# A change to a kernel

A Trainium2 kernel in raw Bass. Each change is traced through the code before it is run; then its result is given, and at the end why.

## The inputs

From the reference program:

~~~python
D_MODEL = 1024
BATCH = 1
SEQ = 256
DEPTH = 1
EPS = 1e-5
NEG_INF = -1e30
A_HEADS = 8
A_HEAD_DIM = 64
A_WIDTH = A_HEADS * A_HEAD_DIM
A_PATTERNS = ((128, 1), (512, 4), (2048, 16))
A_QBLOCK = 64
B_HEADS = 8
B_NOPE = 64
B_ROPE = 32
B_V = 64
B_WIDTH = B_HEADS * B_V
Q_LORA = 256
KV_LORA = 128
ROPE_THETA = 10000.0
B_QBLOCK = 128
OFF_QA = 0
OFF_KA = OFF_QA + A_WIDTH
OFF_VA = OFF_KA + A_WIDTH
OFF_CQ = OFF_VA + A_WIDTH
OFF_CKV = OFF_CQ + Q_LORA
OFF_KR = OFF_CKV + KV_LORA
OFF_GA = OFF_KR + B_ROPE
OFF_GB = OFF_GA + D_MODEL
IN_COLS = OFF_GB + D_MODEL
N_EXPERTS = 32
TOP_K = 4
D_EXPERT = D_MODEL
SWIGLU_LIMIT = 7.0
SWIGLU_ALPHA = 1.702
MOE_BLOCK = 256
kernel_name = "hybrid_dilated_mla_moe_encoder"
_drawn_inputs = setup_inputs
def setup_inputs(seed: int = 0) -> dict:
    key = jax.random.key(seed)
    ks = jax.random.split(key, 20)
    n = jax.random.normal
    f = jnp.float32
    return {
        "x": n(ks[0], (BATCH, SEQ, D_MODEL), f),
        "norm1_g": 1.0 + 0.02 * n(ks[1], (DEPTH, D_MODEL), f),
        "w_in": n(ks[2], (DEPTH, D_MODEL, IN_COLS), f) * D_MODEL ** -0.5,
        "q_a_norm_g": 1.0 + 0.02 * n(ks[3], (DEPTH, Q_LORA), f),
        "kv_a_norm_g": 1.0 + 0.02 * n(ks[4], (DEPTH, KV_LORA), f),
        "w_uq": n(ks[5], (DEPTH, Q_LORA, B_HEADS, B_NOPE + B_ROPE), f) * Q_LORA ** -0.5,
        "w_uk": n(ks[6], (DEPTH, KV_LORA, B_HEADS, B_NOPE), f) * KV_LORA ** -0.5,
        "w_uv": n(ks[7], (DEPTH, KV_LORA, B_HEADS, B_V), f) * KV_LORA ** -0.5,
        "w_a_out": n(ks[8], (DEPTH, A_WIDTH, D_MODEL), f) * A_WIDTH ** -0.5,
        "w_b_out": n(ks[9], (DEPTH, B_WIDTH, D_MODEL), f) * B_WIDTH ** -0.5,
        "w_o": n(ks[10], (DEPTH, D_MODEL, D_MODEL), f) * D_MODEL ** -0.5,
        "norm2_g": 1.0 + 0.02 * n(ks[11], (DEPTH, D_MODEL), f),
        "w_router": n(ks[12], (DEPTH, D_MODEL, N_EXPERTS), f) * D_MODEL ** -0.5,
        "b_router": 0.01 * n(ks[13], (DEPTH, N_EXPERTS), f),
        "w_gate_up": n(ks[14], (DEPTH, N_EXPERTS, D_MODEL, 2 * D_EXPERT), f) * D_MODEL ** -0.5,
        "b_gate_up": 0.02 * n(ks[15], (DEPTH, N_EXPERTS, 2 * D_EXPERT), f),
        "w_down": n(ks[16], (DEPTH, N_EXPERTS, D_EXPERT, D_MODEL), f) * D_EXPERT ** -0.5,
        "b_down": 0.02 * n(ks[17], (DEPTH, N_EXPERTS, D_MODEL), f),
        "final_g": 1.0 + 0.02 * n(ks[18], (D_MODEL,), f),
    }
def setup_inputs(seed=0):
    import zlib
    import numpy as np
    out = dict(_drawn_inputs(seed))
    spreads = {}
    factors = {'q_a_norm_g': 8.0,
     'kv_a_norm_g': 5.21,
     'b_gate_up': 5.153,
     'b_down': 24.136,
     'final_g': 24.584,
     'norm2_g': 3.252,
     'b_router': 4.075}
    for name, (base, spread) in spreads.items():
        noise = np.random.default_rng([zlib.crc32(name.encode()), seed]).standard_normal(out[name].shape)
        drawn = base * np.exp(spread * noise) if base else spread * noise
        out[name] = __import__('jax').numpy.asarray(drawn.astype(out[name].dtype))
    for name, factor in factors.items():
        out[name] = (out[name] * factor).astype(out[name].dtype)
    return out
~~~

## The kernel

This version passes the check below. Parts that the changes do not touch are left out, as marked.

~~~python
import math
from contextlib import ExitStack
import numpy as np
import concourse.bass as bass
from concourse import mybir
F32 = mybir.dt.float32
I32 = mybir.dt.int32
ALU = mybir.AluOpType
ACT = mybir.ActivationFunctionType
AX_X = mybir.AxisListType.X
P = 128
D = 1024
SEQ = 256
TT = SEQ // P
KT = D // P
# ... lines 16 to 19 left out
NOPE, ROPE = 64, 32
# ... lines 21 to 26 left out
SCALE_B = QK_B ** -0.5
# ... lines 28 to 30 left out
E = 32
TOP = 4
F = D
LIMIT, ALPHA = 7.0, 1.702
CAP = 64
ROUNDS = SEQ // CAP
BANK = 512
SLOT = 2048
RING = 24
LATE = 16
COLS = 20
FRONT = [("latent", 2), ("qk", 4), ("v", 2), ("uq", 1), ("uk", 1), ("uv", 1), ("gates", 8), ("out", 4), ("wo", 4)]
# ... lines 43 to 45 left out
N_FRONT = sum(n for _, n in FRONT)
UP_SLOTS = KT
DOWN_SLOTS = KT // 2
PER_EXPERT = UP_SLOTS + DOWN_SLOTS
PAIR = RING // PER_EXPERT
SPAN = 4
TURNS = E // PAIR
UNROLL = 2 * PAIR
def constants():
    p = np.arange(P)
    ident = np.eye(P)
# ... lines 57 to 61 left out
    slot = np.arange(CAP)
    slots = np.tile(slot, (P, 1))
    before = (p[:, None] < p[None, :]).astype(np.float32)
# ... lines 65 to 72 left out
    at, place = 0, {}
# ... lines 74 to 86 left out
    for half in range(2):
# ... lines 88 to 96 left out
    at = 0
# ... lines 98 to 106 left out
def build(nc, x, x_cols, norm2_g, w_router, b_router, b_gate_up, b_down, final_g,
# ... lines 108 to 111 left out
    with ExitStack() as ctx:
        def sb(name, shape, dt=F32):
            return ctx.enter_context(nc.sbuf_tensor(name, shape, dt))
        def sem(name):
            return ctx.enter_context(nc.semaphore(name))
        ring = sb("ring", [P, RING, SLOT])
# ... lines 118 to 120 left out
        sums = sb("sums", [P, 16])
# ... lines 122 to 171 left out
        gate_c, up_c = (held(2048 + n * BANK, BANK) for n in range(2))
        sig, y_e = (held(4096 + n * BANK, BANK) for n in range(2))
        actT, act_v = gate_c, up_c
# ... lines 175 to 186 left out
        gf = flat[:, PER_EXPERT * SLOT:PER_EXPERT * SLOT + D]
        final = shaped(flat[:, (PER_EXPERT + 1) * SLOT:(PER_EXPERT + 2) * SLOT], TT, D)
# ... lines 189 to 191 left out
        ident = cst("ident")
        cos2 = cst("cos").rearrange("p (t n) -> p t n", t=TT)
        sin2 = cst("sin").rearrange("p (t n) -> p t n", t=TT)
        slots, before, ones, fold = (cst(n) for n in ("slots", "before", "ones", "fold"))
        ps = ctx.enter_context(nc.psum_tensor("ps", [P, 8, BANK], F32))
        GATE, UP, Y, MIX, SUM = 0, 1, 2, 3, 4
# ... lines 198 to 202 left out
        loaded = [sem(f"slot_loaded{s}") for s in range(RING)]
        grouped = [sem(f"group_loaded{g}") for g in range(RING // SPAN)]
        freed = sem("ring_freed")
        squares, power, ms = sem("squares"), sem("power"), sem("mean_squares")
# ... lines 207 to 230 left out
        pick_ready, gated_ready, gathered, gathered_low, xT_ready, xT_high = (sem(n) for n in ("pick_ready", "gated_ready", "gathered", "gathered_low", "xT_ready", "xT_high"))
        gT_done, gT_ready, up_done, clamped, sig_ready = (sem(n) for n in ("gatedT_done", "gatedT_ready", "up_done", "clamped", "sig_ready"))
        act_ready, actT_done, actT_ready, y_ready = (sem(n) for n in ("act_ready", "actT_done", "actT_ready", "y_ready"))
        first_banks = sem("first_banks_done")
        clamped2, raised, scattered = sem("clamped_up"), sem("raised"), sem("scattered")
        v_loaded, v_pick, v_gathered, v_xT, v_gTd, v_gT = (sem("over_" + n) for n in (
            "loaded", "pick", "gathered", "xT", "gatedT_done", "gatedT"))
# ... lines 238 to 244 stand in the diff
        down_rows = down_units.rearrange("s p n -> p s n")
        front_rows = front_slots.rearrange("s p n -> p s n")
        def slot(n, *shape):
            return shaped(ring[:, n % LATE, 0:int(np.prod(shape))], *shape)
        def front_loads(at):
            return len(range(at, N_FRONT, LATE)) if at < LATE else 0
        def through(name):
# ... lines 252 to 256 left out
        def fine(turn, at):
            return turn in (0, 1, TURNS - 1)
        block = ctx.enter_context(nc.Block())
        @block.sync
        def _(sp):
            widths = {"latent": 4 * LATENT, "uq": 2 * HEADS * QK_B, "uk": HEADS * NOPE, "uv": HEADS * HD}
            front = []
            for name, count in FRONT:
                w = widths.get(name, SLOT)
                for n in range(FIRST[name], FIRST[name] + count):
                    front.append((ring[:, n % LATE, 0:w], front_rows[:, n, 0:w]))
# ... lines 268 to 274 left out
            sp.dma_start(dst[:, 2 * LATENT:], src[:, 2 * LATENT:]).then_inc(loaded[0], 16)
# ... lines 276 to 279 left out
            for n, (dst, src) in enumerate(front):
                if n == 0:
                    continue
                if n >= LATE:
                    sp.wait_ge(freed, n - LATE + 1)
                sp.dma_start(dst, src).then_inc(loaded[n % LATE], 16)
# ... lines 286 to 292 left out
            def unit(i, g):
                u, j = divmod(g, PER_EXPERT // SPAN)
                if j < UP_SLOTS // SPAN:
                    return up_rows[:, bass.ds(i * (PAIR * UP_SLOTS // SPAN) + (u * UP_SLOTS // SPAN + j), 1), :]
                return down_rows[:, bass.ds(i * (PAIR * DOWN_SLOTS // SPAN) + (u * DOWN_SLOTS // SPAN + j - UP_SLOTS // SPAN), 1), :]
            def expert_load(i, at):
                g, part = divmod(at, SPAN)
                sp.dma_start(ring[:, at:at + 1, :], unit(i, g)[:, :, part * SLOT:(part + 1) * SLOT]).then_inc(loaded[at], 16)
            def after_front(ats):
                for at in ats:
                    sp.wait_ge(freed, max(range(at, N_FRONT, LATE)) + 1)
# ... lines 304 to 323 left out
            def group_load(i, g):
                sp.wait_ge(freed, i * RING + (N_FRONT - RING + SPAN * (g + 1)))
                sp.dma_start(ring[:, SPAN * g:SPAN * (g + 1), :], unit(i, g)).then_inc(grouped[g], 16)
            def fine_load(i, at):
                sp.wait_ge(freed, i * RING + (N_FRONT - RING + at + 1))
                expert_load(i, at)
            for at in range(RING):
                fine_load(1, at)
# ... lines 332 to 339 stand in the diff
            sp.wait_ge(over_ready, 1)
            any_over = sp.value_load(over[0:1, ROUNDS * E:ROUNDS * E + 1])
            with sp.If(any_over > 0):
                done = sp.alloc_register("over_done_sp")
                sp.reg_mov(done, 0)
                with sp.Fori(1, ROUNDS) as r:
                    with sp.Fori(0, E) as e:
                        need = sp.value_load(over[0:1, bass.ds(r * E + e, 1)])
                        with sp.If(need > 0):
                            k = sp.snap(done)
                            row, low = sp.snap(e * (UP_SLOTS // SPAN)), sp.snap(e * (DOWN_SLOTS // SPAN))
                            sp.reg_add(done, done, 1)
                            sp.wait_ge(scattered, k + 1)
                            for j in range(UP_SLOTS // SPAN):
                                sp.dma_start(ring[:, SPAN * j:SPAN * (j + 1), :], up_rows[:, bass.ds(row + j, 1), :]).then_inc(v_loaded, 16)
                            for j in range(DOWN_SLOTS // SPAN):
                                at = UP_SLOTS + SPAN * j
# ... lines 357 to 363 stand in the diff
            pool.memset(all_ones, 1.0).then_inc(ones_set, 1)
            pool.wait_ge(zeroed, 1)
            for t in range(TT):
                pool.wait_ge(ms, t + 1)
                pool.tensor_tensor(sums[:, 2 + t:3 + t], sums[:, 2 + t:3 + t], eps[:, 0:1], ALU.pow).then_inc(power, 1)
            pool.wait_ge(ms, 3)
            pool.tensor_tensor(sums[:, 8:12], sums[:, 8:12], eps[:, 0:4], ALU.pow).then_inc(power, 1)
            steps = 0
            def turn(rows, a, b, heads):
                nonlocal steps
                half = ROPE // 2
# ... lines 375 to 378 left out
                pool.tensor_tensor(a, rows, c, ALU.mult).then_inc(pool_step, 1)
                pool.tensor_tensor(b, rows, s, ALU.mult).then_inc(pool_step, 1)
                steps += 2
                pool.wait_ge(pool_step, steps)
                if heads:
                    pool.tensor_tensor(rows[:, :, :, 0:half], a[:, :, :, 0:half], b[:, :, :, half:ROPE], ALU.add)
                    return pool.tensor_tensor(rows[:, :, :, half:ROPE], a[:, :, :, half:ROPE], b[:, :, :, 0:half], ALU.add)
                pool.tensor_tensor(rows[:, :, 0:half], a[:, :, 0:half], b[:, :, half:ROPE], ALU.add)
                return pool.tensor_tensor(rows[:, :, half:ROPE], a[:, :, half:ROPE], b[:, :, 0:half], ALU.add)
# ... lines 388 to 394 left out
            for k in range(HEADS):
                if k >= 2:
                    pool.wait_ge(max_ready, k - 1)
                pool.tensor_scalar(bias_a[:, k % 2, :], dist, -2.0 ** (-8.0 * (k + 1) / HEADS), None, ALU.mult).then_inc(pool_step, 1)
                steps += 1
                pool.wait_ge(pool_step, steps)
                pool.tensor_tensor(bias_a[:, k % 2, :], bias_a[:, k % 2, :], log_count, ALU.add).then_inc(biased, 1)
# ... lines 402 to 404 left out
            pool.memset(y_e, 0.0).then_inc(cleared, 1)
# ... lines 406 to 408 left out
            for n in range(2 * TT):
                t = n % TT
                pool.wait_ge(ms, 4 + n)
                pool.tensor_tensor(sums[:, 2 + t:3 + t], sums[:, 2 + t:3 + t], eps[:, 0:1], ALU.pow).then_inc(power, 1)
# ... lines 413 to 415 left out
        def _(act):
            act.wait_ge(zeroed, 1)
            act.activation(warm[:, 0:1], eps[:, 0:1], ACT.Square)
            for t in range(TT):
                act.wait_ge(s_x[t], 16)
                act.activation(squared[:, t, 0:BANK], xrow[:, t, 0:BANK], ACT.Square, scale=D ** -0.5,
                               accum_out=sums[:, 12 + 2 * t:13 + 2 * t]).then_inc(squares, 1)
            for t in range(TT):
                act.wait_ge(freed, through("latent"))
                act.activation(cn[:, t, 0:Q_RANK], ps[:, 4 + t, 0:Q_RANK], ACT.Square, accum_out=sums[:, 4 + t:5 + t])
                act.activation(cn[:, t, Q_RANK:], ps[:, 4 + t, Q_RANK:Q_RANK + KV_RANK], ACT.Square,
                               accum_out=sums[:, 6 + t:7 + t]).then_inc(lat_sq, 1)
            act.wait_ge(freed, through("qk"))
# ... lines 429 to 431 left out
            def exps(k):
                act.wait_ge(max_ready, k + 1)
                for t in range(TT):
                    src, scale = (probs[:, k % 2, t, :], 1.0) if k < HEADS else (ps[:, k % 2, t * SEQ:(t + 1) * SEQ], SCALE_B)
# ... lines 436 to 438 left out
            def take_probsT(k):
                act.wait_ge(pT_ps, k + 1)
                act.activation(probsT[:, k % 2], ps[:, 2 + k % 2, :].rearrange("p (a b) -> p a b", a=TT), ACT.Copy).then_inc(pT_ready, 1)
            exps(0)
            exps(1)
            act.wait_ge(freed, through("v"))
# ... lines 445 to 447 left out
            for p in range(HEADS // 2):
# ... lines 449 to 453 left out
                if p < 2:
                    act.wait_ge(*((uq_half, 1), (freed, through("uq")))[p])
                    act.activation(qb[:, p, 0:5 * QK_B], ps[:, 6, 0:5 * QK_B], ACT.Copy)
                    act.activation(qb[:, p, 5 * QK_B:], ps[:, 7, 0:3 * QK_B], ACT.Copy).then_inc(qb_ready, 1)
                else:
                    act.wait_ge(freed, through(("uk", "uv")[p - 2]))
# ... lines 460 to 465 left out
            for p in range(HEADS // 2):
                act.wait_ge(bT_ps, 2 * p + 1)
                act.activation(qTb[0:QK_B, 2 * p:2 * p + 2, :], ps[0:QK_B, 4 + (2 * p + 2) % 4, :].rearrange("p (a b) -> p a b", a=2),
                               ACT.Copy).then_inc(bq_ready, 1)
# ... lines 470 to 477 left out
            for q in range(4):
                act.dma_start(up_bias[q * E:(q + 1) * E, :], b_gate_up[0][:, q * BANK:(q + 1) * BANK]).then_inc(s_bias, 16)
            act.dma_start(g2, norm2_g[0:1, :].to_broadcast([P, D])).then_inc(s_bias, 16)
            act.wait_ge(cleared, 1)
            for n in range(2):
                act.dma_start(y_e[n * CAP:n * CAP + E, :], b_down[0][:, n * BANK:(n + 1) * BANK]).then_inc(down_bias_in, 16)
            for n in range(4):
                act.wait_ge(gz_ready, 8)
                act.activation(gateT[:, n:2 * KT:4, :], gateT[:, n:2 * KT:4, :], ACT.Sigmoid).then_inc(gates_on, 1)
            def x2_square(t, n):
                act.wait_ge(x2_ready, (1, 2, 3, 5)[2 * t + n])
                act.activation(scrap[:, t, n * BANK:(n + 1) * BANK], xrow[:, t, n * BANK:(n + 1) * BANK], ACT.Square, scale=D ** -0.5,
                               accum_out=sums[:, 4 + 2 * t + n:5 + 2 * t + n]).then_inc(x2_sq, 1)
            def open_sums(t, n):
                return act.activation(ps[:, SUM + 2 * t + n, :], xrow[:, t, n * BANK:(n + 1) * BANK], ACT.Copy)
# ... lines 493 to 495 left out
            act.activation(x2T[:, 4:8, 0:P], ps[:, 1, :].rearrange("p (a b) -> p a b", a=4), ACT.Copy).then_inc(x2T_a, 1)
# ... lines 497 to 504 left out
            for t in range(TT):
                act.wait_ge(top_ready, t + 1)
                last = act.activation(expo[:, t, :], logits[:, t, 0:E], ACT.Exp, bias=sums[:, 12 + t:13 + t])
            last.then_inc(expo_ready, 1)
            act.activation(warm[:, 1:2], eps[:, 0:1], ACT.Sigmoid)
            def take_gatedT(b, bank=MIX):
                return act.activation(gatedT[:, b].rearrange("p a b -> p (a b)"), ps[:, bank, 0:TT * P], ACT.Copy)
            def take_xT(pair, high, bank=UP):
                return act.activation(homes(pair, high).rearrange("p u k s -> p k u s"),
                                      ps[:, bank, :].rearrange("p (k u s) -> p k u s", k=4, u=2), ACT.Copy)
            act.wait_ge(gathered_low, 1)
# ... lines 516 to 526 stand in the diff
                        act.wait_ge(gathered, e + 2)
                        take_xT(u // PAIR + 1, u % PAIR).then_inc(xT_ready, 1)
                    act.wait_ge(freed, i * (UNROLL * PER_EXPERT) + (N_FRONT + (u + 1) * PER_EXPERT))
                    act.activation(y_e, ps[:, Y, :], ACT.Copy).then_inc(y_ready, 1)
            with act.Fori(0, E // UNROLL - 1) as i:
                experts(i)
            experts(E // UNROLL - 1)
            act.wait_ge(over_ready, 1)
            any_over = act.value_load(over[0:1, ROUNDS * E:ROUNDS * E + 1])
            with act.If(any_over > 0):
                done = act.alloc_register("over_done_act")
                act.reg_mov(done, 0)
                with act.Fori(1, ROUNDS) as r:
                    with act.Fori(0, E) as e:
                        need = act.value_load(over[0:1, bass.ds(r * E + e, 1)])
                        with act.If(need > 0):
                            k = act.snap(done)
                            act.wait_ge(v_gathered, k + 1)
                            act.activation(xT_over, ps[:, MIX, :].rearrange("p (k s) -> p k s", k=KT), ACT.Copy).then_inc(v_xT, 1)
                            act.wait_ge(v_gTd, k + 1)
                            take_gatedT(0).then_inc(v_gT, 1)
                            act.wait_ge(v_cl, k + 1)
                            act.activation(sig, gate_c, ACT.Sigmoid, scale=ALPHA).then_inc(v_sig, 1)
                            act.wait_ge(v_yd, k + 1)
                            act.activation(y_e, ps[:, Y, :], ACT.Copy).then_inc(v_y, 1)
                            act.wait_ge(scattered, k + 2)
                            act.reg_add(done, done, 1)
                        act.nop()
                act.nop()
            for t in range(TT):
                for n in range(2):
# ... lines 558 to 567 stand in the diff
            step = [0]
            def step_wait():
                dve.wait_ge(dve_step, step[0])
            def stepped(ins):
                ins.then_inc(dve_step, 1)
                step[0] += 1
            for k in range(KT):
                if k in (0, 2, 4):
                    dve.wait_ge(s_xT[k // 2], 16)
                dve.tensor_scalar(hT[:, k, :], hT[:, k, :], g1[:, k:k + 1], None, ALU.mult).then_inc(hT_ready, 1)
            dve.wait_ge(s_ident, 16)
            for t in range(TT):
                dve.wait_ge(s_x[t], 16)
                stepped(dve.tensor_tensor_reduce(squared[:, t, BANK:D], xrow[:, t, BANK:D], xrow[:, t, BANK:D], 1.0 / D, 0.0,
                                                 ALU.mult, ALU.add, sums[:, 13 + 2 * t:14 + 2 * t]))
                step_wait()
                dve.wait_ge(squares, t + 1)
                dve.scalar_tensor_tensor(out=sums[:, 2 + t:3 + t], in0=sums[:, 12 + 2 * t:13 + 2 * t], scalar=EPS,
                                         in1=sums[:, 13 + 2 * t:14 + 2 * t], op0=ALU.add, op1=ALU.add).then_inc(ms, 1)
            for t in range(TT):
                dve.wait_ge(power, t + 1)
                dve.tensor_scalar(diag[:, t, :], ident, sums[:, 2 + t:3 + t], None, ALU.mult).then_inc(diag_ready, 1)
            dve.wait_ge(row_ready, 1)
            for j in range(4):
                dve.wait_ge(*((hT_read, 1), (freed, 1), (hT_read, 2), (freed, 2))[j])
                dve.tensor_tensor(hT[:, 2 * j:2 * j + 2, :], hT[:, 2 * j:2 * j + 2, :], ps[:, 6, 0:SEQ].unsqueeze(1).to_broadcast([P, 2, SEQ]),
                                  ALU.mult).then_inc(hT_normed, 1)
            dve.wait_ge(lat_sq, TT)
            stepped(dve.tensor_tensor(sums[:, 12:14], sums[:, 2:4], sums[:, 2:4], ALU.mult))
            step_wait()
            dve.scalar_tensor_tensor(out=sums[:, 8:10], in0=sums[:, 4:6], scalar=1.0 / Q_RANK, in1=sums[:, 12:14], op0=ALU.mult, op1=ALU.mult)
            stepped(dve.scalar_tensor_tensor(out=sums[:, 10:12], in0=sums[:, 6:8], scalar=1.0 / KV_RANK, in1=sums[:, 12:14], op0=ALU.mult, op1=ALU.mult))
            step_wait()
            dve.tensor_scalar(sums[:, 8:12], sums[:, 8:12], EPS, None, ALU.add).then_inc(ms, 1)
# ... lines 602 to 604 left out
            dve.wait_ge(power, 3)
# ... lines 606 to 612 left out
            dve.wait_ge(freed, through("qk"))
# ... lines 614 to 619 left out
            dve.tensor_scalar(cT[:, 2, :], ps[:, 5, 0:SEQ], gkv, None, ALU.mult).then_inc(cT_ready, 1)
            def maxes(k):
# ... lines 622 to 634 left out
                dve.tensor_scalar(soft[:, b, 0:2], soft[:, b, 6:8], -1.0 if k < HEADS else -SCALE_B, None, ALU.mult).then_inc(max_ready, 1)
# ... lines 636 to 646 left out
            def take_gates(g):
                dve.wait_ge(freed, FIRST["gates"] + g + 1)
# ... lines 649 to 666 left out
            dve.tensor_tensor(router_w, router_w, g2_col.unsqueeze(2).to_broadcast([P, KT, E]), ALU.mult).then_inc(router_ready, 1)
# ... lines 668 to 676 left out
            for d in range(KT):
# ... lines 678 to 682 left out
                dve.tensor_tensor(gateT[:, d, :], gateT[:, d, :], gateT[:, KT + d, :], ALU.add).then_inc(merged, 1)
# ... lines 684 to 687 left out
            def residual(t, n, part=slice(0, BANK)):
                dve.wait_ge(*((wo_done, 1), (wo_done, 1), (wo_done, 2), (freed, through("wo")))[2 * t + n])
                a, z = n * BANK + part.start, n * BANK + part.stop
                dve.tensor_tensor(xrow[:, t, a:z], xrow[:, t, a:z], ps[:, SUM + 2 * t + n, part], ALU.add).then_inc(x2_ready, 1)
# ... lines 692 to 694 left out
            def take_last_x2T(part):
                dve.wait_ge(x2T_ps, 4 + part)
                dve.tensor_copy(x2T[:, 4 + 2 * part:6 + 2 * part, P:2 * P],
                                ps[:, (MIX, UP)[part], 0:2 * P].rearrange("p (a b) -> p a b", a=2)).then_inc(x2T_v, 1)
# ... lines 699 to 701 left out
            def choose(t):
                dve.wait_ge(power, 4 + t)
# ... lines 704 to 710 left out
                dve.tensor_scalar(sums[:, 12 + t:13 + t], best[:, t, 0:1], -1.0, None, ALU.mult).then_inc(top_ready, 1)
# ... lines 712 to 715 left out
            def normed(t, n):
                a = n * BANK
                dve.scalar_tensor_tensor(out=h2[:, t, a:a + BANK], in0=xrow[:, t, a:a + BANK], scalar=sums[:, 2 + t:3 + t], in1=g2[:, a:a + BANK],
                                         op0=ALU.mult, op1=ALU.mult).then_inc(h2_ready, 1)
# ... lines 720 to 758 left out
            def build_gated(b, e, je):
                for t in range(TT):
                    dve.tensor_scalar(gated[:, b, t, :].rearrange("p (n s) -> p n s", n=2), slots.unsqueeze(1).to_broadcast([P, 2, CAP]), places[:, t, bass.ds(je, 1)], routing[:, t, bass.ds(e, 1)],
                                      ALU.is_equal, ALU.mult)
                return dve.tensor_copy(expert_row[:, b, :], fold[:, bass.ds(e, 1)].to_broadcast([P, CAP]))
            def clamp_gate():
                return dve.tensor_scalar(gate_c, ps[:, GATE, :], LIMIT, None, ALU.min)
            def clamp_up():
                return dve.tensor_scalar(up_c, ps[:, UP, :], LIMIT, -LIMIT, ALU.min, ALU.max)
# ... lines 768 to 770 left out
            for r in range(ROUNDS):
                stepped(dve.tensor_scalar(over[0:1, r * E:(r + 1) * E], totals, float(CAP * r), None, ALU.is_gt))
            stepped(dve.tensor_reduce(sums[0:1, 14:15], totals, AX_X, ALU.max))
            step_wait()
            dve.tensor_scalar(over[0:1, ROUNDS * E:ROUNDS * E + 1], sums[0:1, 14:15], float(CAP), None, ALU.is_gt).then_inc(over_ready, 1)
            dve.wait_ge(gathered, 1)
            dve.tensor_copy(homes(0, 1).rearrange("p u k s -> p k u s"), ps[:, MIX, :].rearrange("p (k u s) -> p k u s", k=4, u=2)).then_inc(xT_high, 1)
            dve.wait_ge(expo_ready, 1)
            stepped(dve.tensor_tensor(expo[:, :, :], expo[:, :, :], chosen[:, :, :], ALU.mult))
            step_wait()
            stepped(dve.tensor_reduce(sums[:, 4:6], expo[:, :, :], AX_X, ALU.add))
            step_wait()
            stepped(dve.reciprocal(sums[:, 6:8], sums[:, 4:6]))
            step_wait()
            for t in range(TT):
                last = dve.tensor_scalar(routing[:, t, 0:E], expo[:, t, :], sums[:, 6 + t:7 + t], None, ALU.mult)
            last.then_inc(rout_ready, 1)
            dve.wait_ge(rout_ready, 1)
            dve.wait_ge(moe_zero, 4)
            for n in range(2):
                a = n * CAP
                last = dve.tensor_copy(gated[:, 1, :, a:a + E], routing[:, :, 0:E])
            last.then_inc(first_gates, 1)
# ... lines 794 to 809 stand in the diff
                    dve.scalar_tensor_tensor(out=up_c, in0=up_c, scalar=1.0, in1=gate_c, op0=ALU.add, op1=ALU.mult).then_inc(raised, 1)
                    dve.wait_ge(raised, e + 1)
                    dve.wait_ge(sig_ready, e + 1)
# ... lines 813 to 819 stand in the diff
                dve.wait_ge(scattered, 1)
                done = dve.alloc_register("over_done_dve")
                dve.reg_mov(done, 0)
                with dve.Fori(1, ROUNDS) as r:
                    with dve.Fori(0, E) as e:
                        need = dve.value_load(over[0:1, bass.ds(r * E + e, 1)])
                        with dve.If(need > 0):
                            k = dve.snap(done)
                            build_picks(0, r * E + e)
                            build_gated(0, e, r * E + e).then_inc(v_pick, 1)
# ... lines 830 to 835 left out
                            dve.scalar_tensor_tensor(out=up_c, in0=up_c, scalar=1.0, in1=gate_c, op0=ALU.add, op1=ALU.mult).then_inc(v_raised, 1)
                            dve.wait_ge(v_raised, k + 1)
                            dve.wait_ge(v_sig, k + 1)
                            dve.tensor_tensor(act_v, up_c, sig, ALU.mult).then_inc(v_act, 1)
                            dve.wait_ge(v_aTd, k + 1)
                            dve.tensor_copy(actT, ps[:, MIX, :]).then_inc(v_aT, 1)
                            dve.wait_ge(scattered, k + 2)
# ... lines 843 to 861 stand in the diff
                pe.wait_ge(loaded[n % LATE], 16 * (n // LATE + 1))
            pe.wait_ge(ones_set, 1)
            for n in range(9):
                pe.matmul(ps[:, 7, 0:P], all_ones, all_ones, start=True, stop=True)
            for k in range(KT):
                pe.wait_ge(hT_ready, k + 1)
                if k == 0:
# ... lines 869 to 871 left out
                w = slot(FIRST["latent"] + k // 4, 4, LATENT)
# ... lines 873 to 882 left out
                if k == 3:
                    last.then_inc(freed, 1)
            last.then_inc(freed, 1)
            for k in range(KT):
# ... lines 887 to 889 left out
                w = slot(FIRST["qk"] + k // 2, 2, 2 * AW)
# ... lines 891 to 893 left out
                if k % 2:
                    last.then_inc(freed, 1)
# ... lines 896 to 933 left out
            for k in range(KT):
# ... lines 935 to 943 left out
                if k % 4 == 3:
                    last.then_inc(freed, 1)
            def latent_part(n):
# ... lines 947 to 949 left out
                if n < 2:
# ... lines 951 to 954 left out
                    last.then_inc((uq_half, freed)[n], 1)
# ... lines 956 to 958 left out
                last.then_inc(freed, 1)
# ... lines 960 to 982 left out
            def gates(g):
# ... lines 984 to 991 left out
                last.then_inc(freed, 1)
# ... lines 993 to 1018 left out
            mix_out(3, 0).then_inc(freed, 1)
# ... lines 1020 to 1025 left out
            for d in range(4, KT):
                pe.wait_ge(merged, d - 3)
                last = mix_out(d, 0)
                if d in (4, 7):
                    last.then_inc(freed, 1)
# ... lines 1031 to 1037 left out
            def turn_last_rows(part):
                pe.wait_ge(x2_ready, 4 + part)
# ... lines 1040 to 1052 left out
            for k in range(KT):
# ... lines 1054 to 1058 left out
                if k == 0:
                    last.then_inc(freed, 1)
            last.then_inc(wo_done, 1)
            def picked(bank, q, k, t, first, last):
                return pe.matmul(ps[:, bank, q * 2 * CAP:(q + 1) * 2 * CAP], h2[:, t, k * P:(k + 1) * P], pick[:, t, :], start=first, stop=last,
                                 skip_group_check=True)
# ... lines 1065 to 1082 left out
            for k in range(KT):
                last = project(1, k, 1)
                if k % 2:
                    last.then_inc(freed, 1)
                if k == 1:
                    pe.wait_ge(chosen_ready, 1)
                    pe.matmul(ps[:, UP, 0:E], before, chosen[:, 0, :], start=True, stop=True).then_inc(count_done, 1)
# ... lines 1090 to 1106 left out
            pe.matmul(ps[:, UP, E:2 * E], before, chosen[:, 1, :], start=False, stop=True).then_inc(count_done, 1)
# ... lines 1108 to 1113 left out
            def gather(k):
                for t in range(TT):
                    last = picked(UP, k % 4, k, t, t == 0, t == TT - 1)
                return last
            def gather_over():
                for k in range(KT):
                    for t in range(TT):
                        last = pe.matmul(ps[:, MIX, k * CAP:(k + 1) * CAP], h2[:, t, k * P:(k + 1) * P], pick[:, t, 0:CAP], start=t == 0, stop=t == TT - 1)
                return last
            def turn(rows, bank=MIX):
                for c in range(4):
                    last = pe.transpose(ps[:, bank, c * P:(c + 1) * P], rows[:, c * P:(c + 1) * P], ident)
                return last
            def turn_gated(b, bank=MIX):
                for t in range(TT):
                    last = pe.transpose(ps[:, bank, t * P:(t + 1) * P], gated[:, b, t, :], ident)
                return last
            def lhs(rows, k):
                a = k % 4 * P + k // 4 * CAP
                return rows[:, a:a + CAP]
            def halves(at):
                return ring[:, at, 0:F], ring[:, at, F:2 * F]
            def up_tile(x, k, w, up_sem):
                for bank in (UP, GATE):
                    for n in range(2):
                        last = pe.matmul(ps[n * CAP:(n + 1) * CAP, bank, :], x, w[bank - GATE][:, n * BANK:(n + 1) * BANK],
                                         start=k == 0, stop=k == KT - 1, skip_group_check=True)
                    if bank == UP and k == KT - 1:
                        last.then_inc(up_sem, 1)
                return last
            def up_biases(b):
                for bank, n in ((GATE, 0), (UP, 1), (GATE, 1), (UP, 0)):
# ... lines 1146 to 1162 stand in the diff
                    e = i * UNROLL + u
                    b = u % 2
                    pair = u // PAIR
                    def use(j):
                        at = u % PAIR * PER_EXPERT + j
                        turn = i * (UNROLL // PAIR) + pair
                        if static and fine(turn, at):
                            pe.wait_ge(loaded[at], 16 * (front_loads(at) + sum(fine(n, at) for n in range(turn + 1))))
                        elif at % SPAN == 0:
                            pe.wait_ge(grouped[at // SPAN], i * (16 * UNROLL // PAIR) + 16 * (pair - 1))
                        return halves(at)
                    for k in range(KT):
                        if static and e == 0 and k == 4:
                            pe.wait_ge(xT_high, 1)
                        up_tile(homes(pair, k // 4)[:, b, k % 4, :], k, use(k), up_done).then_inc(freed, 1)
                        if static and e == 0 and k == 1:
                            pe.wait_ge(over_ready, 1)
                            pe.wait_ge(first_gates, 1)
                            turn_gated(1, Y).then_inc(first_ps, 1)
                        if k == 5:
                            pe.wait_ge(gated_ready, e + 1)
# ... lines 1184 to 1186 left out
                    following = not (static and e >= E - PAIR)
                    if static and e == 0:
                        pe.wait_ge(opened, 1)
                    pe.wait_ge(y_ready, e + 1)
                    for n in range(2 * TT):
                        scatter(1 - b, n)
                    if following:
                        if b == 0:
                            pe.wait_ge(pick_ready, i * (UNROLL // PAIR) + (pair + 3))
# ... lines 1196 to 1201 stand in the diff
                        for k in range(4 * b + 1, 4 * b + 4):
                            last = gather(k)
                        last.then_inc(gathered, 1)
# ... lines 1205 to 1219 stand in the diff
            any_over = pe.value_load(over[0:1, ROUNDS * E:ROUNDS * E + 1])
            with pe.If(any_over > 0):
                done = pe.alloc_register("over_done_pe")
                pe.reg_mov(done, 0)
                with pe.Fori(1, ROUNDS) as r:
                    with pe.Fori(0, E) as e:
                        need = pe.value_load(over[0:1, bass.ds(r * E + e, 1)])
                        with pe.If(need > 0):
                            k = pe.snap(done)
# ... lines 1229 to 1232 left out
                            pe.wait_ge(v_loaded, k * (16 * PER_EXPERT // SPAN) + 16 * PER_EXPERT // SPAN)
                            for j in range(KT):
                                last = up_tile(xT_over[:, j, :], j, halves(j), v_up)
                                if j == 0:
                                    up_biases(0)
                            last.then_inc(v_gate, 1)
                            pe.wait_ge(v_gT, k + 1)
                            pe.wait_ge(v_act, k + 1)
# ... lines 1241 to 1247 stand in the diff
                                last = scatter(0, n)
                            last.then_inc(scattered, 1)
                            pe.reg_add(done, done, 1)
                        pe.nop()
                pe.nop()
            pe.nop()
INPUTS = ["x", "norm2_g", "w_router", "b_router", "b_gate_up", "b_down", "final_g"]
FRONT_WEIGHTS = ["w_in", "w_uq", "w_uk", "w_uv", "w_a_out", "w_b_out", "w_o"]
def kernel(**inputs):
# ... lines 1257 to 1269 left out
    out = nc.dram_tensor("out", (1, SEQ, D), F32, kind="ExternalOutput").ap()
    build(nc, *args, out)
    return run_bass_kernel_spmd(nc, [arrays], core_ids=[0]).results[0]["out"]
~~~

## The check

Each version is built for the chip and then run in the instruction-level simulator with its race detector on. The run must end, and the outputs must be finite and agree with the reference within bounds. A version can fail by a data race, a semaphore race, a deadlock, NaN or inf, wrong values, a read of memory that it has not written, or a refusal by the build. The simulator fills memory that was never written with NaN and refuses most reads of bytes that still belong to an earlier tile.

## Change 1, to the kernel above

~~~diff
--- before.py
+++ after.py
@@ -238,7 +238,10 @@
         v_up, v_cl, v_sig, v_act, v_aTd, v_aT, v_yd, v_y = (sem("over_" + n) for n in (
             "up_done", "clamped", "sig", "act", "actT_done", "actT", "y_done", "y"))
         v_gate, v_cl2, v_raised = sem("over_gate_done"), sem("over_clamped_up"), sem("over_raised")
-        fin_sq, fin_ready, s_out = sem("fin_squares"), sem("fin_ready"), sem("stored")
+        last_clamped, last_sig, last_act = sem("last_clamped"), sem("last_sig"), sem("last_act")
+        last_turned, last_actT, last_half = sem("last_turned"), sem("last_actT"), sem("last_half_loaded")
+        weighed = sem("weighed")
+        fin_sq, fin_ready, fin_odd, s_out = sem("fin_squares"), sem("fin_ready"), sem("fin_odd_ready"), sem("stored")
         x_rows = x[0].rearrange("(t p) d -> p t d", p=P)
         out_rows = out[0].rearrange("(t p) d -> p t d", p=P)
         up_rows = up_units.rearrange("s p n -> p s n")
@@ -332,8 +335,12 @@
             with sp.Fori(2, TURNS - 1) as i:
                 for g in range(RING // SPAN):
                     group_load(i, g)
-            for at in range(RING):
+            for at in (*range(RING - 3), RING - 2, RING - 3):
                 fine_load(TURNS - 1, at)
+            sp.wait_ge(freed, N_FRONT + (TURNS - 1) * RING)
+            for half, signal in enumerate((last_half, loaded[RING - 1])):
+                part = slice(half * D, (half + 1) * D)
+                sp.dma_start(ring[:, RING - 1:RING, part], unit(TURNS - 1, RING // SPAN - 1)[:, :, (SPAN - 1) * SLOT + half * D:(SPAN - 1) * SLOT + (half + 1) * D]).then_inc(signal, 16)
             sp.wait_ge(freed, N_FRONT + (TURNS - 1) * RING + PER_EXPERT + 1)
             sp.dma_start(gf, final_g.rearrange("(a d) -> a d", a=1).to_broadcast([P, D])).then_inc(s_gf, 16)
             sp.wait_ge(freed, N_FRONT + E * PER_EXPERT)
@@ -357,7 +364,10 @@
                                 sp.dma_start(ring[:, at:at + SPAN, :], down_rows[:, bass.ds(low + j, 1), :]).then_inc(v_loaded, 16)
                         sp.nop()
                 sp.nop()
-            sp.nop()
+            for m in (0, 2):
+                sp.wait_ge(fin_ready, m // 2 + 1)
+                sp.dma_start(out_rows[:, m // 2:m // 2 + 1, 0:BANK], final[:, m // 2:m // 2 + 1, 0:BANK]).then_inc(s_out, 16)
+            sp.wait_ge(s_out, 16 * 2 * TT)
         @block.gpsimd
         def _(pool):
             pool.memset(eps[:, :], -0.5).then_inc(zeroed, 1)
@@ -516,11 +526,23 @@
             take_xT(0, 0, GATE).then_inc(xT_ready, 1)
             act.wait_ge(first_ps, 1)
             take_gatedT(1, Y).then_inc(y_ready, 1)
+            def last_expert():
+                for h in range(2):
+                    cols = slice(h * SEQ, (h + 1) * SEQ)
+                    act.wait_ge(last_clamped, h + 1)
+                    act.activation(sig[:, cols], gate_c[:, cols], ACT.Sigmoid, scale=ALPHA).then_inc(last_sig, 1)
+                act.wait_ge(last_turned, 1)
+                act.activation(actT[:, 0:SEQ], ps[:, MIX, 0:SEQ], ACT.Copy).then_inc(last_actT, 1)
+                act.wait_ge(freed, N_FRONT + E * PER_EXPERT)
+                act.activation(y_e[:, 0:SEQ], ps[:, Y, 0:SEQ], ACT.Copy).then_inc(y_ready, 1)
             def experts(i):
                 for u in range(UNROLL):
                     e = i * UNROLL + u
                     act.wait_ge(gT_done, e + 1)
                     take_gatedT(u % 2).then_inc(gT_ready, 1)
+                    if isinstance(i, int) and e == E - 1:
+                        last_expert()
+                        continue
                     act.wait_ge(clamped, e + 1)
                     act.activation(sig, gate_c, ACT.Sigmoid, scale=ALPHA).then_inc(sig_ready, 1)
                     if not (isinstance(i, int) and e >= E - PAIR):
@@ -558,10 +580,14 @@
                     act.wait_ge(*((first_banks, 1), (first_banks, 2), (first_banks, 3), (scattered, 1))[2 * t + n])
                     act.activation(h2[:, t, n * BANK:(n + 1) * BANK], ps[:, SUM + 2 * t + n, :], ACT.Square, scale=D ** -0.5,
                                    accum_out=sums[:, 4 + 2 * t + n:5 + 2 * t + n]).then_inc(fin_sq, 1)
-            for m in range(2 * TT):
-                t, a = m // 2, m % 2 * BANK
-                act.wait_ge(fin_ready, m + 1)
-                act.dma_start(out_rows[:, t:t + 1, a:a + BANK], final[:, t:t + 1, a:a + BANK]).then_inc(s_out, 16)
+            def last_scale(t):
+                act.wait_ge(power, 6 + t)
+                act.wait_ge(weighed, 2 * t + 2)
+                act.activation(final[:, t, BANK:D], final[:, t, BANK:D], ACT.Copy, scale=sums[:, 2 + t:3 + t]).then_inc(fin_odd, 1)
+            for t in range(TT):
+                last_scale(t)
+                act.wait_ge(fin_odd, t + 1)
+                act.dma_start(out_rows[:, t:t + 1, BANK:D], final[:, t:t + 1, BANK:D]).then_inc(s_out, 16)
             act.wait_ge(s_out, 16 * 2 * TT)
         @block.vector
         def _(dve):
@@ -794,16 +820,43 @@
             build_gated(0, 0, 0).then_inc(gated_ready, 1)
             dve.wait_ge(first_ps, 1)
             build_gated(1, 1, 1).then_inc(gated_ready, 1)
-            with dve.Fori(0, E // UNROLL) as i:
+            def last_expert():
+                left, right = slice(0, SEQ), slice(SEQ, BANK)
+                def cap_gate(cols):
+                    dve.tensor_scalar(gate_c[:, cols], ps[:, GATE, cols], LIMIT, None, ALU.min).then_inc(last_clamped, 1)
+                def raise_up(h, cols):
+                    dve.wait_ge(clamped2, E)
+                    dve.wait_ge(last_clamped, h + 1)
+                    dve.scalar_tensor_tensor(out=up_c[:, cols], in0=up_c[:, cols], scalar=1.0, in1=gate_c[:, cols],
+                                             op0=ALU.add, op1=ALU.mult).then_inc(raised, 1)
+                def activate(h, cols):
+                    dve.wait_ge(raised, E + h)
+                    dve.wait_ge(last_sig, h + 1)
+                    dve.tensor_tensor(act_v[:, cols], up_c[:, cols], sig[:, cols], ALU.mult).then_inc(last_act, 1)
+                cap_gate(left)
+                raise_up(0, left)
+                cap_gate(right)
+                activate(0, left)
+                raise_up(1, right)
+                activate(1, right)
+                dve.wait_ge(last_turned, 2)
+                dve.tensor_copy(actT[:, right], ps[:, UP, 0:SEQ]).then_inc(last_actT, 1)
+                dve.wait_ge(freed, N_FRONT + E * PER_EXPERT)
+                dve.tensor_copy(y_e[:, right], ps[:, Y, right]).then_inc(y_ready, 1)
+            def experts(i):
                 for u in range(UNROLL):
                     e = i * UNROLL + u
-                    if u % PAIR == 0:
+                    following = not (isinstance(i, int) and e >= E - PAIR)
+                    if u % PAIR == 0 and following:
                         dve.wait_ge(gathered, e + 1)
                         build_picks(0, e + PAIR)
                         build_picks(1, e + PAIR + 1).then_inc(pick_ready, 1)
                     dve.wait_ge(up_done, e + 1)
                     clamp_up().then_inc(clamped2, 1)
                     dve.wait_ge(freed, i * (UNROLL * PER_EXPERT) + (N_FRONT + u * PER_EXPERT + UP_SLOTS))
+                    if isinstance(i, int) and e == E - 1:
+                        last_expert()
+                        continue
                     clamp_gate().then_inc(clamped, 1)
                     dve.wait_ge(clamped, e + 1)
                     dve.wait_ge(clamped2, e + 1)
@@ -813,7 +866,11 @@
                     dve.tensor_tensor(act_v, up_c, sig, ALU.mult).then_inc(act_ready, 1)
                     dve.wait_ge(actT_done, e + 1)
                     dve.tensor_copy(actT, ps[:, MIX, :]).then_inc(actT_ready, 1)
-                    build_gated(u % 2, e + 2, e + 2).then_inc(gated_ready, 1)
+                    if following:
+                        build_gated(u % 2, e + 2, e + 2).then_inc(gated_ready, 1)
+            with dve.Fori(0, E // UNROLL - 1) as i:
+                experts(i)
+            experts(E // UNROLL - 1)
             dve.wait_ge(over_ready, 1)
             any_over = dve.value_load(over[0:1, ROUNDS * E:ROUNDS * E + 1])
             with dve.If(any_over > 0):
@@ -843,19 +900,24 @@
                             dve.reg_add(done, done, 1)
                         dve.nop()
                 dve.nop()
-            def last_norm(t, n):
+            def weigh(t, n):
+                dve.wait_ge(*((first_banks, 1), (first_banks, 2), (first_banks, 3), (scattered, 1))[2 * t + n])
+                dve.tensor_tensor(final[:, t, n * BANK:(n + 1) * BANK], ps[:, SUM + 2 * t + n, :], gf[:, n * BANK:(n + 1) * BANK], ALU.mult).then_inc(weighed, 1)
+            def last_scale(t):
                 dve.wait_ge(power, 6 + t)
-                dve.scalar_tensor_tensor(out=final[:, t, n * BANK:(n + 1) * BANK], in0=ps[:, SUM + 2 * t + n, :], scalar=sums[:, 2 + t:3 + t],
-                                         in1=gf[:, n * BANK:(n + 1) * BANK], op0=ALU.mult, op1=ALU.mult).then_inc(fin_ready, 1)
+                dve.wait_ge(weighed, 2 * t + 1)
+                dve.tensor_scalar(final[:, t, 0:BANK], final[:, t, 0:BANK], sums[:, 2 + t:3 + t], None, ALU.mult).then_inc(fin_ready, 1)
             dve.wait_ge(s_gf, 16)
+            weigh(0, 0)
+            weigh(0, 1)
+            weigh(1, 0)
             dve.wait_ge(fin_sq, 2)
             mean_square(0).then_inc(ms, 1)
-            last_norm(0, 0)
+            weigh(1, 1)
+            last_scale(0)
             dve.wait_ge(fin_sq, 4)
             mean_square(1).then_inc(ms, 1)
-            last_norm(0, 1)
-            last_norm(1, 0)
-            last_norm(1, 1)
+            last_scale(1)
         @block.tensor
         def _(pe):
             def arrived(n):
@@ -1146,17 +1208,34 @@
                     rows = slice(E * (2 * (bank - GATE) + n), E * (2 * (bank - GATE) + n + 1))
                     pe.matmul(ps[n * CAP:(n + 1) * CAP, bank, :], expert_row[rows, b, :], up_bias[rows, :], start=False, stop=False,
                               skip_group_check=True)
-            def down_tile(k, w):
+            def down_tile(k, w, first, last):
                 for n in range(2):
-                    last = pe.matmul(ps[n * CAP:(n + 1) * CAP, Y, :], lhs(actT, k), w[:, n * BANK:(n + 1) * BANK],
-                                     start=k == 0, stop=k == KT - 1, skip_group_check=True)
-                return last
+                    done = pe.matmul(ps[n * CAP:(n + 1) * CAP, Y, :], lhs(actT, k), w[:, n * BANK:(n + 1) * BANK],
+                                     start=first, stop=last, skip_group_check=True)
+                return done
             def scatter(b, n):
                 t, half = divmod(n, 2)
                 rows = slice(half * CAP, (half + 1) * CAP)
                 return pe.matmul(ps[:, SUM + n, :], gatedT[rows, b, t, :], y_e[rows, :], start=False, stop=False, skip_group_check=True)
             pe.wait_ge(down_bias_in, 32)
             pe.wait_ge(xT_ready, 1)
+            def last_expert(use):
+                for h in range(2):
+                    pe.wait_ge(last_act, h + 1)
+                    for c in range(2):
+                        last = pe.transpose(ps[:, (MIX, UP)[h], c * P:(c + 1) * P], act_v[:, (2 * h + c) * P:(2 * h + c + 1) * P], ident)
+                    last.then_inc(last_turned, 1)
+                for m, j in enumerate((0, 2, 1, 3)):
+                    pe.wait_ge(last_actT, m // 2 + 1)
+                    if m == 3:
+                        pe.wait_ge(last_half, 16)
+                    else:
+                        w = use(UP_SLOTS + j)
+                    for c in range(2):
+                        if m == 3:
+                            w = halves(RING - 1) if c == 0 else use(UP_SLOTS + j)
+                        last = down_tile(2 * j + c, w[c], m == 0 and c == 0, m == 3 and c == 1)
+                    last.then_inc(freed, 1)
             def experts(i):
                 static = isinstance(i, int)
                 for u in range(UNROLL):
@@ -1196,6 +1275,9 @@
                         pe.wait_ge(clamped2, e + 1)
                         gather(4 * b)
                     pe.wait_ge(gT_ready, e + 1)
+                    if static and e == E - 1:
+                        last_expert(use)
+                        continue
                     pe.wait_ge(act_ready, e + 1)
                     turn(act_v).then_inc(actT_done, 1)
                     if following:
@@ -1205,15 +1287,15 @@
                     pe.wait_ge(actT_ready, e + 1)
                     for j in range(DOWN_SLOTS):
                         w = use(UP_SLOTS + j)
-                        down_tile(2 * j, w[0])
-                        down_tile(2 * j + 1, w[1]).then_inc(freed, 1)
+                        down_tile(2 * j, w[0], j == 0, False)
+                        down_tile(2 * j + 1, w[1], False, j == DOWN_SLOTS - 1).then_inc(freed, 1)
                     if following:
                         pe.wait_ge(xT_ready, e + 2)
             experts(0)
             with pe.Fori(1, E // UNROLL - 1) as i:
                 experts(i)
             experts(E // UNROLL - 1)
-            pe.wait_ge(y_ready, E + 1)
+            pe.wait_ge(y_ready, E + 2)
             for n in range(2 * TT):
                 scatter((E - 1) % 2, n).then_inc(first_banks if n < 3 else scattered, 1)
             pe.wait_ge(over_ready, 1)
@@ -1241,7 +1323,7 @@
                             turn(act_v).then_inc(v_aTd, 1)
                             pe.wait_ge(v_aT, k + 1)
                             for j in range(KT):
-                                last = down_tile(j, slot(UP_SLOTS + j // 2, 2, D)[:, j % 2, :])
+                                last = down_tile(j, slot(UP_SLOTS + j // 2, 2, D)[:, j % 2, :], j == 0, j == KT - 1)
                             last.then_inc(v_yd, 1)
                             pe.wait_ge(v_y, k + 1)
                             for n in range(2 * TT):
~~~

### Trace

1. Hunks in order.
 - Semaphores: adds `last_clamped`, `last_sig`, `last_act`, `last_turned`, `last_actT`, `last_half`, `weighed`, `fin_odd`.
 - SP loads: turn 15 issues slots 0..20, 22, 21, then slot 23 in two halves on `last_half` and `loaded[23]`.
 - SP tail: stores the even column half of each row tile, then waits for `s_out`.
 - ACT: `last_expert()` handles e = 31 in column halves of `sig`, `actT` and `y_e`.
 - ACT tail: `last_scale(t)` scales the odd halves in place and stores them.
 - DVE: `last_expert()`, a body split into Fori 0..6 plus a static tail, and `following` guards.
 - DVE tail: `weigh` multiplies SUM banks by `gf`; `last_scale` scales the even halves.
 - PE: `down_tile` takes start/stop flags; `last_expert(use)` transposes into MIX and UP and takes j = 0, 2, 1, 3; `y_ready` waits for E + 2; the overflow call is adapted.

2. SP counts. N_FRONT = 27, RING = 24, TURNS = 16. `fine_load(15, at)` waits for freed 364 + at: 384 for at = 20, 386 for 22, 385 for 21. The halves wait for 27 + 15*24 = 387, which is what slot 23 would wait for (364 + 23). `unit(15, 5)` gives u = 1, j = 2, so down row 31. The columns are 3*2048 + half*1024, 1024 wide. Each destination half matches `halves(23)`. Closed.

3. PE slot waits. For e = 31, `use(UP_SLOTS + j)` gives at = 20 + j. At m = 3 the first half waits for `last_half` 16, and the second calls `use(11)`, which waits for `loaded[23]`. That count still rises by one 16 in turn 15. Both halves have their own wait. Closed.

4. Down order. `lhs(actT, k)` starts at k%4*128 + k//4*64.
 - j = 0 reads k = 0, 1 (columns 0, 128); j = 2 reads k = 4, 5 (64, 192). All lie in 0:256.
 - j = 1 reads k = 2, 3 (256, 384); j = 3 reads k = 6, 7 (320, 448). All lie in 256:512.
 - Only k = 0 has `first`, and only k = 7 has `last`. The two `n` outputs begin at partitions 0 and 64, so they clear different quadrants.
 - `freed` rises four times, to 411. Closed.

5. DVE counts into the tail. Fori 0..6 covers e = 0..27 and the static call 28..31. `build_gated` runs twice before the loop and for e = 0..29, so `gated_ready` reaches 32, which PE needs at e = 31. `raised` stands at 31 after e = 30; `raise_up(0)` makes 32 and `raise_up(1)` 33, matching `wait_ge(raised, E + h)`. `clamped2` reaches 32 with e = 31's `clamp_up`. Closed.

6. Aliases: `actT, act_v = gate_c, up_c`. ACT overwrites `gate_c` left after `last_turned` 1. That follows PE's wait for `last_act` 1, which follows DVE's `raise_up(0)` and the left sigmoid. DVE overwrites the right half after `last_turned` 2, which follows `raise_up(1)`, and DVE itself waited for `last_sig` 2. Every earlier reader is done. PE's write to UP follows `clamp_up` through `last_act` 2, and its write to MIX follows `gT_ready`. Closed.

7. Which engine supplies each value of `last_actT`? Two increments exist:
 - ACT: `act.wait_ge(last_turned, 1)` then `act.activation(actT[:, 0:SEQ], ...).then_inc(last_actT, 1)`.
 - DVE: `dve.wait_ge(last_turned, 2)` then `dve.tensor_copy(actT[:, right], ...).then_inc(last_actT, 1)`.
 PE waits `pe.wait_ge(last_actT, m // 2 + 1)`: 1 for m = 0 and 1, 2 for m = 2 and 3. The wait for 1 is meant for the left half.

8. Is the ACT increment forced first? PE runs both transpose groups before its first `last_actT` wait:
 - `last_turned` 1 needs `last_act` 1; `last_turned` 2 needs `last_act` 2.
 - `last_act` 2 needs `last_sig` 2, which ACT emits before it waits for `last_turned`.
 - Nothing DVE waits for includes ACT's left copy. Once `last_turned` is 2, ACT's copy and DVE's copy are concurrent.
 If ACT is late, DVE's increment makes the count 1, PE passes, and the matmuls for k = 0 and 1 read `actT` left without ordering against ACT's write. In the likely timing ACT comes first, but the overview page of the Trainium skill says engines run in parallel and synchronize only through semaphores, so no order is promised. DVE's increment is also unordered with PE's wait for 1. This is a semaphore that two unordered increments can satisfy. It stands.

9. Do the other shared counters have the fault?
 - `y_ready` rises in both ACT and DVE for e = 31. It stands at 32 after e = 30, and PE waits for 34, which needs both. PE's wait for 32 precedes freed 411, on which both new increments depend.
 - `s_out` rises from SP and ACT, and both waits are for the full 64.
 - `fin_ready` is DVE's and `fin_odd` ACT's; `last_turned`, `last_act`, `last_sig` and `last_clamped` each have one engine.
 Only `last_actT` has an intermediate wait across two producers.

10. PSUM reads of one bank by two engines.
 - At freed 411, ACT reads `ps[:, Y, 0:SEQ]` and DVE reads `ps[:, Y, right]`: one bank, all quadrants, unordered.
 - `weigh(t, n)` reads SUM + 2t + n on the same signal as ACT's Square of that bank.
 The PSUM page of the Trainium skill says ScalarE and VectorE reads of one bank and quadrant collide even at disjoint columns. That is a further hazard if the check applies the rule to two reads. Both places come after the `last_actT` wait, since freed 411 follows all the down tiles.

11. Tail. `weigh` writes `final` after the last down tile has finished with those ring slots, and `gf` has arrived by `s_gf`. `weighed` is 1, 2, 3, 4 in the order (0,0), (0,1), (1,0), (1,1), so the waits 2t + 1 and 2t + 2 name the right halves. ACT's scale waits for power 6 + t and `weighed`; its store waits for `fin_odd`. SP waits for `fin_ready` 1 and 2. No cycle appears: `mean_square(0)` needs `fin_sq` 2, which needs only `first_banks`.

12. Weighing. The arithmetic, slot counts and aliases hold. The first fault met is PE's wait for `last_actT` 1, which either ACT's or DVE's unordered increment can meet; it exists whichever arrives first. The Y and SUM bank reads are second, later in the run. A semaphore race report is expected. The remaining doubt is whether the detector accepts the favourable timing, or names it as a data race instead.

Verdict before the run: it fails with a semaphore race (chance of passing: 14 in 100).

### Result

The version failed with a semaphore race.

~~~text
SemaphoreRace: DVE (I-1454) increments semaphore 245:last_actT from 1 to 2 and is not ordered after PE (I-3293)'s wait for it >= 1, which can be met by Activation (I-708) (incremented it to 1) and also by this update: on hardware the wait may pass after either.
~~~

## Trying a fix

Steps 7 and 8 found it: semaphore 245, `last_actT`, is raised by Activation I-708 and DVE I-1454, while PE I-3293 waits for 1. The halves need separate counts. `actT_ready` serves the right half: DVE alone raises it, it stands at 31, and step 9 finds no second such wait.

~~~diff
--- before.py
+++ after.py
@@ -841,5 +841,5 @@
                 activate(1, right)
                 dve.wait_ge(last_turned, 2)
-                dve.tensor_copy(actT[:, right], ps[:, UP, 0:SEQ]).then_inc(last_actT, 1)
+                dve.tensor_copy(actT[:, right], ps[:, UP, 0:SEQ]).then_inc(actT_ready, 1)
                 dve.wait_ge(freed, N_FRONT + E * PER_EXPERT)
                 dve.tensor_copy(y_e[:, right], ps[:, Y, right]).then_inc(y_ready, 1)
@@ -1227,5 +1227,5 @@
                     last.then_inc(last_turned, 1)
                 for m, j in enumerate((0, 2, 1, 3)):
-                    pe.wait_ge(last_actT, m // 2 + 1)
+                    pe.wait_ge(*((last_actT, 1), (actT_ready, E))[m // 2])
                     if m == 3:
                         pe.wait_ge(last_half, 16)
~~~

Only ACT can now meet the wait for `last_actT` 1, and only DVE's right copy takes `actT_ready` from 31 to 32. That increment follows `last_turned` 2, hence PE's earlier wait for 31. No semaphore is added and no cycle appears. The risk is a later fault so far hidden: the shared reads of the Y and SUM banks in step 10, or the rewritten output tail. A pass is likelier than not. Chance of passing: 77 in 100.

The patched version failed with a data race.

~~~text
PsumBankConflict: PSUM bank conflict (core 0): Activation READ(ps) and the earlier DVE READ(ps) both use PSUM bank 2, partitions 0-31, and nothing orders them: the earlier instruction is DVE instruction #548 and engine Activation is only synchronized with DVE instructions through #547. Two engines may not access one 2048-byte PSUM bank within the same 32-partition quadrant at the same time, reads included and whether or not their bytes overlap (here partitions 0-127 on DVE and 0-127 on Activation): the bank is one single-ported RAM per partition and the hardware does not arbitrate. On trn2 the NEFF runs to completion and NRT reports TRAINIUM_NC_ERROR_TYPE_PSUM_COLLISION (NRT_EXEC_COMPLETED_WITH_ERR, code 1004), a colliding read can return corrupted data and a colliding Activation or DVE write is mostly dropped; measured for every pairing of a PE write, an Activation read or write and a DVE read or write in one block, clean across quadrants and across banks. Order the two with a semaphore wait, or put them on different banks. (neuron-cc's scheduler fences such pairs, in a pass concour
~~~

### A second try, on top of the first

The `last_actT` race is gone and a fault that it hid now shows: the one in step 10. Bank 2 is `Y`. Change 1 splits its evacuation, so DVE #548 reads `ps[:, Y, right]` and Activation reads `ps[:, Y, 0:SEQ]`, both after `freed` 411 alone. Activation knows DVE only through #547. All four quadrants are shared, and disjoint columns do not help. The message is cut in its final parenthesis. The same slip stands in `weigh`: it and ACT's Square of the same `SUM` bank start from the same `first_banks` or `scattered` count. A repair has to order each pair. ACT can wait for `y_ready` E + 1, which DVE's increment from 32 supplies; `weigh` can wait for that bank's own `fin_sq` count, 2t + n + 1.

~~~diff
--- before.py
+++ after.py
@@ -535,4 +535,5 @@
                 act.activation(actT[:, 0:SEQ], ps[:, MIX, 0:SEQ], ACT.Copy).then_inc(last_actT, 1)
                 act.wait_ge(freed, N_FRONT + E * PER_EXPERT)
+                act.wait_ge(y_ready, E + 1)
                 act.activation(y_e[:, 0:SEQ], ps[:, Y, 0:SEQ], ACT.Copy).then_inc(y_ready, 1)
             def experts(i):
@@ -902,5 +903,5 @@
                 dve.nop()
             def weigh(t, n):
-                dve.wait_ge(*((first_banks, 1), (first_banks, 2), (first_banks, 3), (scattered, 1))[2 * t + n])
+                dve.wait_ge(fin_sq, 2 * t + n + 1)
                 dve.tensor_tensor(final[:, t, n * BANK:(n + 1) * BANK], ps[:, SUM + 2 * t + n, :], gf[:, n * BANK:(n + 1) * BANK], ALU.mult).then_inc(weighed, 1)
             def last_scale(t):
~~~

ACT's own increment follows its wait for 33, so only DVE can meet it, and PE still needs 34. Each Square waits for its scatter and raises `fin_sq` in order, so `weigh` gets both the finished sum and an idle bank. ACT asks for `weighed` only after all four Squares, so no cycle closes. What remains is the tail's in-place scaling and stores, which the run has not yet reached, and any left-out reader of these banks. Chance of passing: 85 in 100.

The patched version passed the check.

The run confirms that no fault the check reports is left; the patched version was not run on a chip. The patch cures both faults, but gives up the overlap of the two `Y` copies and of each `weigh` with its Square. Two sentences of the tries are too strict. The halves did not have to have separate counts: ordering DVE's increment of `last_actT` after ACT's would also make the wait for 1 sound. Nor did a repair have to order each pair of reads: the message also allows different banks. No run tested the `weigh` hunk alone. `weigh(1, 0)` now waits for `fin_sq` 3 and stands before `mean_square(0)`, which needs 2; it could move behind it.

## Why change 1 failed

Two rules decide. An update that a wait does not count, but that can meet it in place of one that it counts, must be ordered after that wait, or after the updates that the wait counts. Two engines' accesses to one PSUM bank and quadrant must be ordered too, reads included.

Before the change DVE alone copied all of `actT` and ACT alone all of `Y`, so neither split existed. `last_norm` read a `SUM` bank only after `power`, which follows `mean_square` and so both Squares of that row tile.

A chip can give wrong values. The Trainium skill's architecture page says engines run in parallel and synchronize only through semaphores. If DVE came first, PE could load `actT` left while it still held `gate_c` data. That order was not run.

The trace in hindsight. Step 8 decided the first failure, with step 7. The doubt whether favourable timing would be accepted is settled: it is not.

Step 10 was right as well, and its condition is met: the checker does apply the rule to two reads. The first try's run shows it for Y. The same rule covers the SUM reads, which no run reported; the patched version orders both.

One side claim is too narrow: step 11 says `fin_sq` 2 "needs only `first_banks`", but ACT's Squares also stand behind `act.wait_ge(over_ready, 1)` and the overflow branch in its queue; no cycle follows from that. Step 11 also names the wrong reader: `final` starts at `(PER_EXPERT + 1) * SLOT`, which is ring slot 13, and expert 31 reads that slot in its up tile k = 1, not in a down tile; the order it claims still holds.

To carry over. When a stage is split between two engines, check every wait below the full total of a semaphore that both increment by 1: unless the increments it does not count are ordered after those it counts or after the wait itself, the count does not say which half is ready. Then check the PSUM banks: halves of one bank by column still share it, and even two reads of it by different engines need an order where they share a 32-partition quadrant.
